# A change to a kernel

A Trainium2 kernel in Tile. Each change is traced through the code before it is run; then its result is given, and at the end why.

## The inputs

From the reference program:

~~~python
D_MODEL = 1024
BATCH = 1
SEQ = 128
DEPTH = 2
DEC_BATCH = 1
DEC_SEQ = 512
PAST_LEN = 128
GRID_W = 64
N_MOD = 9
D_FF = 2816
EPS = 1e-6
POOL_GROUPS = 4
POOL_GW = 64
POOL_W = POOL_GROUPS * POOL_GW
POOL_WINDOWS = (2, 4, 8, 16)
SGU_GROUPS = 4
SGU_GW = 64
SGU_W = SGU_GROUPS * SGU_GW
CHUNK = 128
MLA_HEADS = 8
QK_NOPE = 64
QK_ROPE = 32
V_HEAD = 64
Q_LORA = 256
KV_LORA = 128
MLA_W = MLA_HEADS * V_HEAD
ROPE_THETA = 10000.0
Q_BLOCK = 128
CONV_W = 256
CONV_K = 3
N_BRANCH = 4
IN_WIDTHS = (POOL_W, SGU_W, SGU_W, Q_LORA, KV_LORA, QK_ROPE, CONV_W, CONV_W, CONV_W)
IN_SPLITS = tuple(int(v) for v in np.cumsum(IN_WIDTHS)[:-1])
D_IN = int(sum(IN_WIDTHS))
kernel_name = 'hybrid_diffusion_parallel_mixer_step'
_drawn_inputs = setup_inputs
def setup_inputs(seed: int = 0) -> dict:
    key = jax.random.key(seed)
    ks = iter(jax.random.split(key, 40))
    def nrm(shape, scale):
        return jax.random.normal(next(ks), shape, jnp.float32) * scale
    def gain(shape):
        return 1.0 + nrm(shape, 0.02)
    D, L = D_MODEL, DEPTH
    return {
        'x_prompt': nrm((BATCH, SEQ, D), 1.0),
        'x_sample': nrm((DEC_BATCH, DEC_SEQ, D), 1.0),
        'cache_ckv': nrm((DEC_BATCH, DEPTH, PAST_LEN, KV_LORA), 1.0),
        'cache_krope': nrm((DEC_BATCH, DEPTH, PAST_LEN, QK_ROPE), 1.0),
        'c': nrm((DEC_BATCH, D), 1.0),
        'c_ctx': nrm((D,), 1.0),
        'w_mod': nrm((L, D, N_MOD * D), 0.5 * D ** -0.5),
        'b_mod': nrm((L, N_MOD * D), 0.01),
        'g_pre': gain((L, 3, D)),
        'g_post': gain((L, 3, D)),
        'w_ffn_gu': nrm((L, 2, D, 2 * D_FF), D ** -0.5),
        'w_ffn_dn': nrm((L, 2, D_FF, D), D_FF ** -0.5),
        'w_in': nrm((L, D, D_IN), D ** -0.5),
        'w_pool': nrm((L, POOL_GROUPS, POOL_GW, POOL_GW), POOL_GW ** -0.5),
        'pool_scale': gain((L, POOL_W)),
        'g_sgu': gain((L, SGU_W)),
        'w_sgu': nrm((L, SGU_GROUPS, CHUNK, CHUNK), CHUNK ** -0.5),
        'b_sgu': 1.0 + nrm((L, SGU_GROUPS, CHUNK), 0.01),
        'g_q': gain((L, Q_LORA)),
        'w_uq': nrm((L, Q_LORA, MLA_HEADS * (QK_NOPE + QK_ROPE)), Q_LORA ** -0.5),
        'g_kv': gain((L, KV_LORA)),
        'w_ukv': nrm((L, KV_LORA, MLA_HEADS * (QK_NOPE + V_HEAD)), KV_LORA ** -0.5),
        'conv_w': nrm((L, CONV_K, CONV_W), CONV_K ** -0.5),
        'w_br_pool': nrm((L, POOL_W, D), POOL_W ** -0.5),
        'w_br_sgu': nrm((L, SGU_W, D), SGU_W ** -0.5),
        'w_br_mla': nrm((L, MLA_W, D), MLA_W ** -0.5),
        'w_br_conv': nrm((L, CONV_W, D), CONV_W ** -0.5),
        'w_gate': nrm((L, D, N_BRANCH * D), D ** -0.5),
        'b_gate': nrm((L, N_BRANCH * D), 0.01),
        'w_o': nrm((L, D, D), D ** -0.5),
    }
def setup_inputs(seed=0):
    import zlib
    import numpy as np
    out = dict(_drawn_inputs(seed))
    spreads = {}
    factors = {'cache_ckv': 8.0,
     'cache_krope': 8.0,
     'b_mod': 2.977,
     'g_post': 5.329,
     'pool_scale': 8.0,
     'g_sgu': 8.0,
     'b_sgu': 8.0,
     'g_q': 8.0,
     'g_kv': 2.87,
     'b_gate': 8.0}
    for name, (base, spread) in spreads.items():
        noise = np.random.default_rng([zlib.crc32(name.encode()), seed]).standard_normal(out[name].shape)
        drawn = base * np.exp(spread * noise) if base else spread * noise
        out[name] = __import__('jax').numpy.asarray(drawn.astype(out[name].dtype))
    for name, factor in factors.items():
        out[name] = (out[name] * factor).astype(out[name].dtype)
    return out
~~~

## The kernel

This version passes the check below. Parts that the changes do not touch are left out, as marked.

~~~python
from contextlib import ExitStack
import numpy as np
import concourse.bass as bass
import concourse.tile as tile
from concourse import mybir
from concourse.masks import make_identity
F32 = mybir.dt.float32
F32R = mybir.dt.float32r
BF16 = mybir.dt.bfloat16
I32 = mybir.dt.int32
AF = mybir.ActivationFunctionType
ALU = mybir.AluOpType
AX = mybir.AxisListType
P = 128
DEPTH = 2
D = 1024
KC = 8
TP = 128
TS = 512
T = TP + TS
HW = T // 2
# ... lines 22 to 26 left out
HK = KC // 2 * P
# ... lines 28 to 31 left out
PADW = 672
PO, SO = 8, 152
PTW = 5 * 256
WN = max(4 * NK + 2 * 1152 + 2 * PTW + T, 6 * T + 7 * PADW, 8 * T + 2 * 1280)
# ... lines 36 to 45 left out
class Task:
    def __init__(self, name, fn, units=(), side=0, gen=(None, 0), ahead=2, flush=True):
        self.name, self.fn, self.units, self.side, self.gen, self.ahead = name, fn, units, side, gen, ahead
        self.flush = flush
class Piece:
    def __init__(self, kind, gate, up, env):
# ... lines 52 to 58 stand in the diff
        self.n = 0
    def nm(self, s):
        self.n += 1
        return f"{s}_{self.n}"
    def setup(self):
        tc, nc, ctx, a = self.tc, self.nc, self.ctx, self.a
        pool = lambda name, bufs, **kw: ctx.enter_context(tc.tile_pool(name=name, bufs=bufs, **kw))
# ... lines 66 to 91 left out
        self.d_sc = self.dram.tile([P, 2, D], F32, name="d_sc")
        self.d_x = self.dram.tile([P, KC, T], F32, name="d_x")
        self.d_f = self.dram.tile([KC, P, T], F32, name="d_f")
        self.d_acc = self.dram.tile([KC, P, T], F32, name="d_acc")
    def ps(self):
        return self.psum.tile([P, 2, 512], F32, tag="ps", name=self.nm("ps"))
    def t3(self):
        return self.tp.tile([P, HW], F32, tag="t3", name=self.nm("t3"), bufs=5)
    def t6(self):
        return self.tp.tile([P, T], F32, tag="t6", name=self.nm("t6"), bufs=4)
    def s6(self):
        return self.tp.tile([P, T], F32, tag="s6", name=self.nm("s6"), bufs=3)
    def slot(self, s, dt):
        return self.slots.tile([P, KC, T], dt, tag=s, name=self.nm("slot" + s))
    def unit_tile(self, small, w, dt, tag):
        if small:
            return self.sp.tile([P, 256], dt, tag="s" + tag, name=self.nm("s" + tag),
                                bufs=2 if tag == "raw" else 3)[:, :w]
        return self.wp.tile([P, 1024], dt, tag=tag, name=self.nm(tag))[:, :w]
    def advance(self, small, upto, later=None):
# ... lines 112 to 115 left out
        if small and self.sp is None:
            return
        while st["split"] < min(n, upto):
            self.fetch(small)
            r = st["raw"].pop(0)
            if isinstance(r, Piece):
                st["out"].append(self.make_piece(r))
                st["split"] += 1
# ... lines 124 to 126 left out
            lo = self.unit_tile(small, w, F32R, "wl")
            if later is None:
                self.split(h, lo, r)
            else:
                nc.scalar.copy(h, r)
                later.append(lambda h=h, lo=lo, r=r: nc.vector.tensor_sub(lo, r, h.bitcast(F32)))
            st["out"].append((h, lo))
            st["split"] += 1
    def fetch(self, small):
        st = self.streams[small]
        while st["dma"] < min(st["limit"], st["split"] + (2 if small else 3)):
            ap = st["plan"][st["dma"]]
            if isinstance(ap, Piece):
                if ap.kind == "b":
                    e = ap.env
                    e["g"] = self.unit_tile(False, 2 * HK, F32, "raw")
                    e["u"] = self.fp.tile([P, 2 * HK], F32, tag="ru", name=self.nm("ru"), bufs=2)
                    self.nc.sync.dma_start(e["g"], ap.gate)
                    self.nc.sync.dma_start(e["u"], ap.up)
# ... lines 146 to 149 left out
            self.nc.sync.dma_start(r, ap)
            st["raw"].append(r)
            st["dma"] += 1
    def make_piece(self, p):
        nc = self.nc
        e = p.env
# ... lines 156 to 178 stand in the diff
    def flush(self):
        later, self.later = self.later, []
        for f in later:
            f()
    def run(self, tasks):
        self.later = []
        small = lambda u: not isinstance(u, Piece) and u.shape[-1] <= 256
        self.streams = [dict(plan=[u for t in tasks for u in t.units if small(u) == k],
                             dma=0, split=0, get=0, raw=[], out=[]) for k in (False, True)]
# ... lines 188 to 191 left out
        for t in tasks:
            ws = []
            for u in t.units:
                st = self.streams[small(u)]
                st["get"] += 1
                self.advance(small(u), st["get"])
                ws.append(st["out"].pop(0))
            if t.units:
                for k in (True, False):
                    self.advance(k, self.streams[k]["get"] + t.ahead)
            if t.flush:
# ... lines 203 to 211 stand in the diff
        for k in range(n):
            (sh, sl), (mh, ml) = sts[k], mvs[k]
            nc.tensor.matmul(out, sh, mh, start=(k == 0), stop=False)
            nc.tensor.matmul(out, sh, ml, start=False, stop=False)
            nc.tensor.matmul(out, sl, mh, start=False, stop=(k == n - 1))
    def proj(self, ps, w, nk, mv, halves=(0, 1), k0=0, first=True, last=True):
        self.projs([(ps, w)], nk, mv, halves, k0, first, last)
    def projs(self, pw, nk, mv, halves, k0=0, first=True, last=True, hook=None):
        mh, ml = mv
        nc = self.nc
        for k in range(nk):
            if hook is not None:
                hook(k)
            ws = slice(k * P, (k + 1) * P)
            for ps, (wh, wl) in pw:
                for i, (st, m) in enumerate(((wh, mh), (wl, mh), (wh, ml))):
                    for hf in halves:
                        nc.tensor.matmul(ps[:, hf, :HW], st[:, ws], m[:, k0 + k, hf * HW:(hf + 1) * HW],
                                         start=(first and k == 0 and i == 0),
                                         stop=(last and k == nk - 1 and i == 2))
    def rsqrt(self, y, src, v, tmp, scale, v2=lambda t: t):
        nc = self.nc
        k = LN2 * 2.0 ** -23
        nc.scalar.activation(v2(v), src, AF.Identity, bias=self.eps[:], scale=scale)
        nc.scalar.activation(tmp, v.bitcast(I32), AF.Exp, bias=self.rsb[:, 1:2], scale=-k)
        nc.scalar.activation(y, v.bitcast(I32), AF.Exp, bias=self.rsb[:, 0:1], scale=-0.5 * k)
        yield
        nc.vector.scalar_tensor_tensor(tmp, tmp, -0.5, v, op0=ALU.mult, op1=ALU.mult)
        nc.vector.scalar_tensor_tensor(y, tmp, 1.5 + 1.67e-4, y, op0=ALU.add, op1=ALU.mult)
        nc.vector.scalar_tensor_tensor(tmp, y, -0.5, v, op0=ALU.mult, op1=ALU.mult)
        nc.vector.tensor_mul(tmp, tmp, y)
        nc.vector.scalar_tensor_tensor(y, tmp, 1.5, y, op0=ALU.add, op1=ALU.mult)
        yield
    def rms_steps(self, y, ssq, scale):
        nc = self.nc
        n = ssq.shape[-1]
        ps = self.ps()
        for i in range(n // HW):
            nc.tensor.matmul(ps[:, i, :HW], self.ones, ssq[:, i * HW:(i + 1) * HW], start=True, stop=True)
        if n == HW:
            return self.rsqrt(y, ps[:, 0, :HW], self.t3(), self.t3(), scale)
        return self.rsqrt(y, ps[:, :, :HW], self.t6(), self.t6(), scale,
                          lambda t: t.rearrange("p (a b) -> p a b", a=2))
    def rms_r(self, y, ssq, scale):
        for _ in self.rms_steps(y, ssq, scale):
            pass
    def cond_silu(self):
        self.sc = self.fp.tile([P, 2, D], F32, tag="sc", name=self.nm("sc"))
        self.nc.sync.dma_start(self.sc, self.d_sc)
    def mods(self, todo, bufs=2):
        nc, a = self.nc, self.a
        loads = []
        def load(i):
            if i < len(todo):
                l, s, c = todo[i]
                wm = self.fp.tile([P, D], F32, tag="wm", name=self.nm("wm"), bufs=bufs)
                nc.sync.dma_start(wm, a["w_mod"][l, s * KC + c])
                loads.append(wm)
        for i in range(bufs - 1):
            load(i)
        yield
        for i, (l, s, c) in enumerate(todo):
            load(i + bufs - 1)
# ... lines 275 to 281 stand in the diff
            if c == KC - 1:
                self.section_done(l, s)
            yield
    def section_done(self, l, s):
        nc = self.nc
        which, st = s % 3, s // 3
        m = self.mod[l][:, s * KC:(s + 1) * KC, :]
        if which == 1:
            g = self.par[l][:, C_GPRE + st * KC:C_GPRE + (st + 1) * KC]
            for j in range(2):
                nc.vector.scalar_tensor_tensor(self.co[l][:, st, :, j], m[:, :, j], 1.0, g,
                                               op0=ALU.add, op1=ALU.mult)
        elif which == 2:
            g = self.par[l][:, C_GPOST + st * KC:C_GPOST + (st + 1) * KC]
            for j in range(2):
                nc.vector.scalar_tensor_tensor(self.co[l][:, 3 + st, :, j], m[:, :, j],
                                               0.5 if st == 1 else 0.25, g,
                                               op0=ALU.mult, op1=ALU.mult)
    def segs(self, hf):
        return ((0, TP, 0), (TP, HW, 1)) if hf == 0 else ((HW, T, 1),)
    def chain(self, hf, ahead, kind, post=None, pre=None, out=None):
# ... lines 303 to 307 left out
        def scaled(src, c, r):
            if c >= KC:
                return None
            t = self.t3()
            nc.gpsimd.tensor_mul(t, src[:, c, s], r)
            return t
        def square(c, q):
            nc.scalar.activation(acc if c == 0 else q, self.x[:, c, s], AF.Square)
            if c:
                (nc.vector if ahead or c % 4 == 0 else nc.gpsimd).tensor_add(acc, acc, q)
        if post is not None:
# ... lines 319 to 321 left out
            self.rms_r(r1, self.ssq[:, s], 0.25 / D)
            solo = lambda c: pre is None and not ahead and c in (0, 3)
# ... lines 324 to 358 left out
        def first(c):
# ... lines 360 to 399 left out
    def evac_branch(self, ps, c, hf, prev):
# ... lines 401 to 407 left out
        def squares():
            if c == 0:
                nc.scalar.activation(ssq[:, s], f[:, c, s], AF.Square)
            else:
                q = self.t3()
# ... lines 413 to 415 left out
    def boundary(self, prev, cur, post, pre):
        tasks = []
        def begin():
            prev["tail_begin"]()
            self.ssq, self.acc, self.R = self.s6(), self.s6(), self.s6()
            self.hn = prev["hn"]() if prev["hn"] is not None else None
            for hf in (0, 1):
                self.gens[hf] = self.chain(hf, hf == fst, kind, post, pre, self.a["y"] if pre is None else None)
        def switch():
            prev["end"]()
            if pre is not None:
                self.h = self.hn
                cur["switch"]()
        def finish():
            for _ in self.gens[snd]:
                pass
            if cur is not None:
                cur["begin"]()
        kind = prev["kind"] + (cur["kind"] if cur is not None else "")
        fst, snd = (0, 1) if kind in ("MF", "F") else (1, 0)
        tasks.append(Task("b_begin", begin))
# ... lines 437 to 439 left out
        steps = STEPS["tail " + kind]
        for mk, n in zip(tail, steps):
            t = mk(snd)
            t.gen = (fst, n)
            tasks.append(t)
        tasks.append(Task("b_switch", switch, gen=(fst, 99)))
        if cur is None:
            tasks.append(Task("b_fin", finish))
            return tasks
        tasks.append(cur["pair"](fst, snd))
        steps = STEPS["head " + kind]
        for mk, n in zip(cur["head"][2:], steps):
            t = mk(fst)
            t.gen = (snd, n)
            tasks.append(t)
        tasks.append(Task("b_fin", finish))
        rest = [cur["pair"](snd, None)] + [mk(snd) for mk in cur["head"][2:]]
# ... lines 457 to 471 stand in the diff
            self.side = None
# ... lines 473 to 478 stand in the diff
            self.gens["sums"] = sums()
        def tail_begin():
            self.f = self.slot(self.fs, F32)
            self.x = self.slot(self.xs, F32)
            fst = slice(HW, T)
# ... lines 484 to 486 left out
            for c in range(KC):
                nc.gpsimd.dma_start(self.f[:, c, fst], self.d_f[c][:, fst])
            src = a["x"] if first else self.d_x
            nc.gpsimd.dma_start(self.x[:, :, fst], src[:, :, fst])
            for c in range(KC):
                nc.gpsimd.dma_start(self.f[:, c, snd], self.d_f[c][:, snd])
            nc.gpsimd.dma_start(self.x[:, :, snd], src[:, :, snd])
        def sums():
            sa, sb = (self.slots.tile([P, 4, KC // 2, HW], F32R, tag=t, name=self.nm("s")) for t in (self.xs, self.fs))
            S["S"] = [(sa[:, i], sb[:, i]) for i in range(4)]
            one, two = slice(0, HW), slice(HW, T)
            f = lambda t: t.bitcast(F32)
            dve = nc.vector
            for k in range(KC // 2):
                a1, a2, s31, s24 = (self.t6() for _ in range(4))
                for d, c in ((a1, k), (a2, KC // 2 + k)):
                    nc.gpsimd.tensor_add(d, f(self.h[0][:, c, :]), f(self.h[1][:, c, :]))
                dve.tensor_sub(s31[:, two], a1[:, two], a2[:, two])
                dve.tensor_sub(s31[:, one], a1[:, one], a1[:, two])
                dve.tensor_sub(s24[:, one], s31[:, two], a1[:, one])
                dve.tensor_add(s24[:, two], a2[:, one], s24[:, one])
                yield
                v = lambda t: t.rearrange("p (a b) -> p a b", a=2)
                for i, t in ((2, s24), (0, s31)):
# ... lines 511 to 517 stand in the diff
                more = isinstance(self.streams[False]["plan"][got], Piece)
                ahead = lambda n: self.advance(False, got + (n if more else max(1, n - 1)))
                xx, zy = self.ps(), self.ps()
                X, Z, Y = xx[:, 0, :HW], zy[:, 0, :HW], zy[:, 1, :HW]
                S3, S1, S2, S4 = S["S"]
                quarter = lambda r, k: [x[:, k * KC // 2:(k + 1) * KC // 2, r * HW:(r + 1) * HW] for x in self.h]
                def product(o, a, w, part, new):
                    n = KC // 2
                    for k in range(n):
                        ws = slice(part * HK + k * P, part * HK + (k + 1) * P)
# ... lines 528 to 568 stand in the diff
                    pass
            self.side = None
            self.ph.close()
        def gate_out(jj, ps, halves):
            t = S["t", jj, halves] = self.t6()
            for v, p in self.views(t, ps, halves):
                nc.scalar.activation(v, p, AF.Tanh, scale=0.5)
                nc.vector.scalar_tensor_tensor(v, v, 1.0, p, op0=ALU.add, op1=ALU.mult)
        def up_out(jj, ps, halves):
            t = S["t", jj, halves]
            for v, p in self.views(t, ps, halves):
                nc.vector.tensor_mul(v, v, p)
            s = slice(halves[0] * HW, (halves[-1] + 1) * HW)
            h, lo = (x[:, jj, s] for x in S["act"])
            self.later.append(lambda: self.split(h, lo, t[:, s]))
        def new_act(j):
            if S.get("part") != j:
# ... lines 586 to 605 stand in the diff
                p0, p1 = self.ps(), self.ps()
                self.projs([(p0, w0), (p1, w1)], KC, self.h, (hf,),
                           hook=lambda k: self.step(snd, snd is not None and k == KC // 2))
# ... lines 609 to 618 stand in the diff
            head.append(lambda hf, j=j: gate(j, j, (hf,)))
            head.append(lambda hf, j=j: up(j, j, (hf,)))
        mid = []
        if first:
            def first_fn(*ws):
                p = [self.ps() for _ in ws]
                self.projs(list(zip(p, ws)), KC, self.h, (0, 1), hook=self.first_hook)
                self.advance(False, 5)
                self.st.close()
                begin()
                self.gens["sums"] = sums()
                new_act(0)
                gate_out(0, p[0], (0, 1))
# ... lines 632 to 641 stand in the diff
                if j >= NJ - ntail:
                    tail.append(lambda hf, j=j, jj=jj: gate(j, jj, (hf,)))
                    tail.append(lambda hf, j=j, jj=jj: up(j, jj, (hf,)))
# ... lines 645 to 683 stand in the diff
        if len(halves) == 2:
            return [(t.rearrange("p (a b) -> p a b", a=2), ps[:, :, :HW])]
        hf = halves[0]
        return [(t[:, hf * HW:(hf + 1) * HW], ps[:, hf, :HW])]
    def mixer(self, l):
        a, nc = self.a, self.nc
        par = self.par[l]
        iu = {n: a["w_in"][l, i] for i, n in enumerate(IN_UNITS)}
        M = {}
        dve, act, pool = nc.vector, nc.scalar, nc.gpsimd
        two = lambda t: t.rearrange("p (a b) -> p a b", a=2)
        def switch():
            self.ph = ExitStack()
            M["p"] = self.ph.enter_context(self.tc.tile_pool(name=self.nm("mix"), bufs=1))
            self.sp = M["p"]
            self.streams[True]["limit"] = len(self.streams[True]["plan"]) * (l + 1) // DEPTH
            M["Z"] = M["p"].tile([P, WN], F32, tag="W", name=self.nm("Z"))
        def begin():
            pool.dma_start(self.d_x, self.x)
            sa = M["A"] = self.slots.tile([P, KC * T], F32, tag=self.xs, name=self.nm("sa"))
# ... lines 704 to 706 left out
            sb = self.slots.tile([P, KC * T], F32R, tag=self.fs, name=self.nm("sb"))
# ... lines 708 to 711 left out
            M["uc"] = M["p"].tile([P, TP], F32, tag="uc", name=self.nm("uc"))
            for b in (0, 3):
                M["br", b] = [M["p"].tile([P, 2, T], F32R, tag=f"br{b}{i}", name=self.nm("br")) for i in range(2)]
            M["ck"], M["kr"] = sa[:, 0:NK], sa[:, NK:2 * NK]
            self.gens["norms"] = norms()
            pool.dma_start(M["ck"][:, TP:TP + 128], a["c_ckv"][l])
            pool.dma_start(M["kr"][64:96, TP:TP + 128], a["c_kr"][l])
        def raw_out(name, o, ps, hf):
            s = slice(hf * HW, (hf + 1) * HW)
            Z = M["Z"]
            act.copy(Z[:, o + s.start:o + s.stop], ps[:, hf, :HW])
            sq = {"ckv": 0, "cq0": T, "cq1": T}.get(name)
            if sq is not None:
                d = Z[:, Z_SQ + sq + s.start:Z_SQ + sq + s.stop]
                if name == "cq1":
                    q = self.t3()
# ... lines 728 to 732 left out
            def fn(w):
                ps = self.ps()
                self.proj(ps, w, KC, self.h, (hf,))
                raw_out(name, o, ps, hf)
            return Task("in_" + name, fn, (iu[name],))
        def pair(hf, snd):
            def fn(w0, w1):
                p0, p1 = self.ps(), self.ps()
                self.projs([(p0, w0), (p1, w1)], KC, self.h, (hf,),
                           hook=lambda k: self.step(snd, snd is not None and k == KC // 2))
                raw_out("ckv", Z_KV, p0, hf)
                raw_out("kr", Z_KR, p1, hf)
# ... lines 745 to 756 left out
            def fn(w):
                ps = self.ps()
                self.proj(ps, w, KC, self.h, (hf,))
                x = zp_buf(cc)
                if hf == 1:
                    pads(x)
                for d, sl in padded(x, hf):
                    act.copy(x[:, d], ps[:, hf, sl])
# ... lines 765 to 769 left out
        def norms():
            Z, ck, kr = M["Z"], M["ck"], M["kr"]
# ... lines 772 to 794 left out
        def rope(dst, src, segs, eng=dve):
            t1, t2 = self.t6(), self.t6()
# ... lines 797 to 805 left out
        def windows(cc):
            x = zp_buf(cc)
            s1, s2, ic = (M["Z"][:, Z_T + i * PADW:Z_T + (i + 1) * PADW] for i in range(3))
            pool.dma_start(ic, a["icnt"][cc])
            pool.tensor_add(s1[:, 1:PADW], x[:, 0:PADW - 1], x[:, 1:PADW])
            if cc == 0:
                pool.tensor_add(s2[64:128, 2:PADW - 1], s1[64:128, 1:PADW - 2], s1[64:128, 3:PADW])
            else:
                pool.tensor_add(s2[:, 2:PADW - 1], s1[:, 1:PADW - 2], s1[:, 3:PADW])
                pool.tensor_add(s1[:, 4:PADW - 3], s2[:, 2:PADW - 5], s2[:, 6:PADW - 1])
                pool.tensor_add(s2[64:128, 8:PADW - 7], s1[64:128, 4:PADW - 11], s1[64:128, 12:PADW - 3])
            lo, hi = PO, PADW - PO
            pool.tensor_mul(ic[0:64, lo:hi], s1[0:64, lo:hi], ic[0:64, lo:hi])
            pool.tensor_mul(ic[64:128, lo:hi], s2[64:128, lo:hi], ic[64:128, lo:hi])
# ... lines 820 to 826 left out
        def pool_out(cc):
            def fn(w):
                ps = self.ps()
                d = [M["br", 0][i][:, cc:cc + 1, :] for i in range(2)]
                self.proj(ps, [x[:, cc * P:(cc + 1) * P] for x in w], 1, d)
                gain = par[:, C_PSC + cc:C_PSC + cc + 1]
                h, lo = (two(x[:, 0, :]) for x in d)
                act.activation(h, ps[:, :, :HW], AF.Identity, scale=gain)
                dve.scalar_tensor_tensor(lo, ps[:, :, :HW], gain, h.bitcast(F32), op0=ALU.mult, op1=ALU.subtract)
# ... lines 836 to 839 left out
            def fn(w):
                hs = (0, 1) if hf is None else (hf,)
                ps = self.ps()
                self.proj(ps, w, KC, self.h, hs)
                for k in hs:
                    for d, sl in padded(None, k):
                        act.copy(conv_buf(0)[:, d], ps[:, k, sl])
            return Task("in_zc", fn, (iu[f"zc{cc}"],), gen=("norms", n))
        def in_zx(cc, hf, n=0):
            def fn(w):
                hs = (0, 1) if hf is None else (hf,)
                ps = self.ps()
                self.proj(ps, w, KC, self.h, hs)
                z, x = conv_buf(0), conv_buf(1)
                if hf != 0:
                    pads(x)
                for k in hs:
                    for d, sl in padded(None, k):
                        dve.tensor_mul(x[:, d], z[:, d], ps[:, k, sl])
                if hf == 1:
                    return
                y = z
                lo, hi = PO, PADW - PO
                tap = lambda k: par[:, C_CONV + k * 2 + cc:C_CONV + k * 2 + cc + 1]
                dve.tensor_scalar_mul(y[:, lo:hi], x[:, lo - 1:hi - 1], tap(0))
                dve.scalar_tensor_tensor(y[:, lo:hi], x[:, lo:hi], tap(1), y[:, lo:hi],
                                         op0=ALU.mult, op1=ALU.add)
                dve.scalar_tensor_tensor(y[:, lo:hi], x[:, lo + 1:hi + 1], tap(2), y[:, lo:hi],
                                         op0=ALU.mult, op1=ALU.add)
# ... lines 869 to 879 left out
        def att_begin():
            W = M["p"].tile([P, WN], F32R, tag="W", name=self.nm("W"))
# ... lines 882 to 901 left out
        def gate(c, i):
            def fn(w):
                ps = self.ps()
                self.proj(ps, w, KC, self.h)
                G[c, i] = t = self.t6()
                act.activation(two(t), ps[:, :, :HW], AF.Tanh, scale=0.5,
                               bias=self.bg[:, l, i * KC + c:i * KC + c + 1])
            return Task("mgate", fn, (a["w_gate"][l, i, c],))
# ... lines 910 to 945 left out
            def fn(w):
                ps = self.ps()
                self.proj(ps, w, 2, M["cqn"])
                qf = self.t6()
                act.copy(two(qf)[0:64], ps[0:64, :, :HW])
                rope(qf, ps[:, :, :HW], ((0, 0, T),))
                self.split(M["q"][0], M["q"][1], qf[0:96])
            return Task("a_q", fn, (a["w_att"][l, hp][:, e * 256:(e + 1) * 256],))
        def a_k(hp):
            def fn(w):
                wh, wl = w
                ps = self.ps()
                for hf in range(2):
                    s = slice(hf * NK // 2, (hf + 1) * NK // 2)
                    self.mm3(ps[:, hf, :NK // 2], [(wh, wl)], [(M["ckvT"][0][:, s], M["ckvT"][1][:, s])])
                for e in range(2):
                    src = ps[64 * e:64 * e + 64, :, :NK // 2]
                    khv, klv = (two(x)[0:64] for x in M["kt"][e])
                    act.copy(khv, src)
                    dve.tensor_sub(klv, src, khv.bitcast(F32))
            return Task("a_k", fn, (a["w_att"][l, hp][:, 512:640],))
        def a_v(hp):
            def fn(w):
                wh, wl = w
                for tl0, n in ((0, 4), (4, 2)):
                    ps = self.ps()
                    pv = ps.rearrange("p a (b c) -> p (a b) c", c=256)
                    for i in range(n):
                        s = slice((tl0 + i) * P, (tl0 + i + 1) * P)
                        self.mm3(pv[:, i, :P], [(M["ckvT"][0][:, s], M["ckvT"][1][:, s])], [(wh, wl)])
                    for e in range(2):
                        vh, vl = (x[:, tl0:tl0 + n, 128 * e:128 * e + 64] for x in M["v"])
                        src = pv[:, 0:n, 64 * e:64 * e + 64]
                        act.copy(vh, src)
                        dve.tensor_sub(vl, src, vh.bitcast(F32))
# ... lines 981 to 996 left out
        def a_score(hp, e, part):
            def fn():
                qh, ql = M["q"]
                kh, kl = M["kt"][e]
                pt = pts(part)
                todo = []
                for qi in range(2):
                    ps = self.ps()
                    b = TP + (2 * part + qi) * P
                    qs = slice(b, b + P)
                    for hf in range(2):
                        s = slice(TP + hf * HW, TP + (hf + 1) * HW)
                        self.mm3(ps[:, hf, :HW], [(qh[:, qs], ql[:, qs])], [(kh[:, s], kl[:, s])])
                    todo.append((pt[qi], ps[:, :, :HW]))
                if part == 0:
                    ps = self.ps()
                    self.mm3(ps[:, 0, :TP], [(qh[:, :TP], ql[:, :TP])], [(kh[:, :TP], kl[:, :TP])])
                    todo.append((pt[2], ps[:, 0, :TP]))
                softmax(todo)
            return Task("a_score", fn)
        def a_tr(hp, e, part):
            def fn():
                pt = pts(part)
                pth, ptl = M["PT"]
                for j0, n in ((0, 3), (3, 2)):
                    ps = self.ps()
                    pv = ps.rearrange("p a b -> p (a b)")
                    for j in range(j0, j0 + n):
                        for qi in range(2):
                            o = (j - j0) * 256 + qi * P
                            nc.tensor.transpose(pv[:, o:o + P], pt[qi][:, j * P:(j + 1) * P], self.ident)
                    w = n * 256
                    outs = [(pth[:, j0 * 256:j0 * 256 + w], ptl[:, j0 * 256:j0 * 256 + w], pv[:, :w])]
                    if j0 and part == 0:
                        nc.tensor.transpose(pv[:, w:w + P], pt[2], self.ident)
                        outs.append((*M["PC"], pv[:, w:w + P]))
                    for h, lo, src in outs:
                        act.copy(h, src)
                    for h, lo, src in outs:
                        dve.tensor_sub(lo, src, h.bitcast(F32))
            return Task("a_tr", fn)
        def a_pv(hp, e, part):
            def fn():
                pth, ptl = M["PT"]
                vh, vl = M["v"]
                vs = slice(64 * e, 64 * e + P)
                ps = self.ps()
                self.mm3(ps[:, 0, :256], [(vh[:, j + 1, vs], vl[:, j + 1, vs]) for j in range(5)],
                         [(pth[:, j * 256:(j + 1) * 256], ptl[:, j * 256:(j + 1) * 256]) for j in range(5)])
                rows = slice(64 * e, 64 * e + 64)
                b = TP + part * 256
                if part == 0:
                    self.mm3(ps[:, 1, :P], [(vh[:, 0, vs], vl[:, 0, vs])],
                             [M["PC"]])
                act.copy(M["att"][rows, hp, b:b + 256], ps[rows, 0, :256])
                if part == 0:
                    act.copy(M["att"][rows, hp, 0:TP], ps[rows, 1, :P])
            return Task("a_pv", fn)
        fill = []
# ... lines 1056 to 1062 stand in the diff
        steps = [(hp, e, part) for hp in range(4) for e in range(2) for part in range(2)]
        mid += [a_k(0), a_q(0, 0), Task("in_u", lambda w: in_u(w, 0), (iu["u0"],)), a_v(0), fill.pop(0)]
        mid.append(a_score(*steps[0]))
        for n, (hp, e, part) in enumerate(steps):
            f = fill[2 * n:2 * n + 2]
            mid += f[:1]
            mid.append(a_tr(hp, e, part))
            nxt = steps[n + 1] if n + 1 < len(steps) else None
            if nxt:
                keys = nxt[2] == 1 and nxt[1] == 1 and nxt[0] < 3
                mid.append(a_score(*nxt))
            mid += f[1:] if nxt else [Task("in_u", lambda w: in_u(w, 1), (iu["u1"],))]
            if nxt and keys:
                mid.append(a_k(nxt[0] + 1))
            mid.append(a_pv(hp, e, part))
            if nxt and nxt[2] == 1 and n + 2 < len(steps):
                mid.append(a_q(*steps[n + 2][:2]))
            if e == 1 and part == 1 and hp < 3:
                mid.append(a_v(hp + 1))
# ... lines 1082 to 1086 left out
        def in_u(w, cc):
            ps = self.ps()
            self.proj(ps, w, KC, self.h)
            if cc:
                act.copy(two(u_parts(1)[0][1]), ps[:, :, :HW])
                return
            c, s = (p[1] for p in u_parts(0))
            act.copy(c, ps[:, 0, :TP])
            act.copy(s[:, 0:HW - TP], ps[:, 0, TP:HW])
            act.copy(s[:, HW - TP:], ps[:, 1, :HW])
        def att_end():
            W = M["p"].tile([P, WN], F32R, tag="W", name=self.nm("W"))
# ... lines 1099 to 1101 left out
            for i in range(4):
                self.split(M["br", 2][0][:, i, :], M["br", 2][1][:, i, :], M["att"][:, i, :])
        def in_v(w0, w1):
# ... lines 1105 to 1121 left out
            for i in range(5):
                s, r = slice(i * 256, (i + 1) * 256), st[:, 1, i:i + 1]
                h, lo = (x[:, s] for x in M["vn"])
# ... lines 1125 to 1179 left out
            def fn(w):
                ps = self.ps()
                self.proj(ps, w, KC, M["mh"], (hf,))
                self.evac_branch(ps, c, hf, False)
# ... lines 1184 to 1190 left out
    def build(self):
# ... lines 1192 to 1195 left out
        self.side = None
        def start():
            self.st = ExitStack()
            sp = self.st.enter_context(self.tc.tile_pool(name="st", bufs=1))
# ... lines 1200 to 1250 left out
            def dot(s, c, j):
                junk = sp.tile([P, D], BF16, tag="junk", name=self.nm("junk"), bufs=1)
# ... lines 1253 to 1264 left out
            def squares():
                sums = (acc, self.s6())
                for c in range(KC):
                    q = sums[c] if c < 2 else self.t6()
                    nc.scalar.activation(q, self.x[:, c, :], AF.Square)
                    if c > 1:
                        nc.vector.tensor_add(sums[c % 2], sums[c % 2], q)
                nc.vector.tensor_add(acc, *sums)
            def hi(c):
                h = hs[c] = self.t6()
                nc.gpsimd.tensor_mul(h, self.x[:, c, :], r)
                for b, e, cd in ((0, TP, 0), (TP, T, 1)):
                    nc.scalar.activation(h[:, b:e], h[:, b:e], AF.Identity, bias=mod[:, c, cd:cd + 1],
                                         scale=co[:, 0, c, cd:cd + 1])
                nc.scalar.copy(self.h[0][:, c, :], h)
            def lo(c):
                nc.vector.tensor_sub(self.h[1][:, c, :], hs.pop(c), self.h[0][:, c, :].bitcast(F32))
            squares()
            silu()
            rs = self.rms_steps(r, acc, 1.0 / D)
            next(rs)
# ... lines 1286 to 1288 left out
            next(rs)
            def hook(k):
# ... lines 1291 to 1300 left out
                if 0 <= k + 1 < KC:
                    lo(k + 1)
                if k == KC - 1:
                    nc.sync.dma_start(self.d_sc, sc)
            hook(-3)
            hook(-2)
            for f in subs:
                f()
# ... lines 1309 to 1316 stand in the diff
        for l in range(DEPTH):
            for st in range(3):
                if st == 1:
                    m = self.mixer(l)
                    cur = dict(kind="M", head=m["head"], pair=m["pair"], mid=m["mid"], tail=m["tail"],
                               switch=m["switch"], begin=m["begin"],
                               tail_begin=m["tail_begin"], end=m["end"], between=m["between"], hn=lambda m=m: m["M"]["mh"])
                else:
# ... lines 1325 to 1331 stand in the diff
                prev, pl = cur, (l, st)
        tasks += self.boundary(prev, None, pl, None)
        self.run(tasks)
def body(tc, a):
    with ExitStack() as ctx:
        with tc.manual_schedule():
# ... lines 1338 to 1354 left out
def _icnt_table():
    t = np.zeros((2, P, PADW), np.float32)
    for g, w in enumerate((2, 4, 8, 16)):
# ... lines 1358 to 1442 left out
~~~

## The check

Each version is built for the chip and then run in the instruction-level simulator with its race detector on. The run must end, and the outputs must be finite and agree with the reference within bounds. A version can fail by a data race, a semaphore race, a deadlock, NaN or inf, wrong values, a read of memory that it has not written, or a refusal by the build. The simulator fills memory that was never written with NaN and refuses most reads of bytes that still belong to an earlier tile. Tile gives a tile its slot at its first write; tiles of one tag take their slots in the order in which the code first writes them, while other ready work may be reordered; a deadlock over slots is found when the kernel is built.

## Change 1, to the kernel above

~~~diff
--- before.py
+++ after.py
@@ -52,7 +52,7 @@
         self.kind, self.gate, self.up, self.env = kind, gate, up, env
 def pieces(gate, up):
     env = {}
-    return tuple(Piece(k, gate, up, env) for k in ("b", "2", "u", "g"))
+    return tuple(Piece(k, gate, up, env) for k in ("b", "t", "u", "4"))
 class Kernel:
     def __init__(self, tc, ctx, a):
         self.tc, self.nc, self.ctx, self.a = tc, tc.nc, ctx, a
@@ -156,23 +156,28 @@
         g, u = e["g"], e["u"]
         one, two = slice(0, HK), slice(HK, 2 * HK)
         add = nc.gpsimd.tensor_add
-        if p.kind == "2":
+        if p.kind == "4":
             h, lo = (self.fp.tile([P, HK], F32R, tag=t, name=self.nm(t)) for t in ("wh2", "wl2"))
-            self.split(h, lo, e["t2"])
+            self.split(h, lo, g[:, two])
             return h, lo
+        if p.kind == "b":
+            t = e["t"] = self.fp.tile([P, 2 * HK], F32, tag="wt", name=self.nm("wt"))
+            add(t[:, one], g[:, one], u[:, one])
+            add(t[:, two], t[:, one], u[:, two])
+            add(u[:, one], u[:, one], u[:, two])
         h = self.unit_tile(False, 2 * HK, F32R, "wh")
         lo = self.unit_tile(False, 2 * HK, F32R, "wl")
-        self.split(h, lo, u if p.kind == "u" else g)
+        self.split(h, lo, {"b": g, "t": e["t"], "u": u}[p.kind])
         if p.kind == "b":
-            t2 = e["t2"] = self.fp.tile([P, HK], F32, tag="wt", name=self.nm("wt"))
-            add(g[:, one], g[:, one], u[:, one])
-            add(t2, g[:, one], u[:, two])
-            add(u[:, one], u[:, one], u[:, two])
-            add(g[:, two], g[:, two], t2)
+            add(g[:, two], g[:, two], e["t"][:, two])
         return h, lo
     def split(self, h, lo, src):
         self.nc.scalar.copy(h, src)
         self.nc.vector.tensor_sub(lo, src, h.bitcast(F32))
+    def mod_steps(self, n):
+        for _ in range(n):
+            if self.side is not None:
+                next(self.side, None)
     def step(self, name=None, k=0):
         for _ in range(k):
             next(self.gens[name], None)
@@ -203,9 +208,7 @@
                 self.flush()
             self.step(*t.gen)
             t.fn(*ws)
-            for _ in range(t.side):
-                if self.side is not None:
-                    next(self.side, None)
+            self.mod_steps(t.side)
     def mm3(self, out, sts, mvs):
         nc = self.nc
         n = len(sts)
@@ -275,7 +278,7 @@
             wm = loads.pop(0)
             ch = s * KC + c
             for j in range(2):
-                junk = self.fp.tile([P, D], BF16, tag="junk", name=self.nm("junk"), bufs=1)
+                junk = self.t6().bitcast(BF16)[:, :D]
                 nc.vector.tensor_tensor_reduce(
                     junk, wm, self.sc[:, j, :], 0.5, self.par[l][:, C_BMOD + ch:C_BMOD + ch + 1],
                     ALU.mult, ALU.add, self.mod[l][:, ch, j:j + 1])
@@ -457,15 +460,15 @@
         for i, t in enumerate(rest):
             tasks.append(t)
             if i in cur["between"]:
-                n, more = cur["between"][i]
-                t.gen = ("norms", n)
+                name, n, more = cur["between"][i]
+                t.gen = (name, n)
                 tasks += more
         return tasks
     def ffn(self, l, st, mod_todo, first=False):
         a, nc = self.a, self.nc
         wg = a["w_gu"][2 * l + st // 2]
         wd = a["w_dn"][2 * l + st // 2]
-        S = {}
+        S, sides = {}, {}
         def begin():
             self.ph = ExitStack()
             self.fp = self.ph.enter_context(self.tc.tile_pool(name=self.nm("ffn"), bufs=1))
@@ -473,6 +476,7 @@
             if mod_todo:
                 self.cond_silu()
                 self.side = self.mods(mod_todo)
+                next(self.side)
             S["act"] = None
         def spill():
             nc.gpsimd.dma_start(self.d_x, self.x)
@@ -511,7 +515,7 @@
                     self.split(sa[:, i:i + 2, k, :], sb[:, i:i + 2, k, :], v(t))
                 yield
         def block(j, jj):
-            def fn(wb, w2, wu, wg2):
+            def fn(wb, wt, wu, w4):
                 if jj == 0:
                     new_act(j)
                 got = self.streams[False]["get"]
@@ -528,41 +532,41 @@
                         for i, (x, y) in enumerate(((0, 0), (1, 0), (0, 1))):
                             nc.tensor.matmul(o, w[x][:, ws], a[y][:, k, :], start=(new and k == 0 and i == 0),
                                              stop=(k == n - 1 and i == 2), skip_group_check=not new)
-                t, u = self.t6(), self.t6()
+                t, u = self.t6(), self.t3()
                 one, two = slice(0, HW), slice(HW, T)
-                k1, k2, k5 = self.t3(), self.t3(), self.t3()
+                k2, k5 = self.t3(), self.t3()
                 product(X, quarter(0, 0), wb, 0, True)
-                nc.scalar.copy(k1, X)
+                nc.scalar.copy(Z, X)
                 self.flush()
-                product(Z, quarter(0, 1), wb, 1, True)
-                nc.vector.tensor_add(t[:, one], k1, Z)
+                product(Y, S1, wt, 0, True)
+                nc.scalar.copy(k5, Y)
+                product(X, S2, wt, 1, False)
+                nc.scalar.copy(k2, X)
+                product(Z, quarter(0, 1), wb, 1, False)
                 ahead(1)
-                if self.side is not None:
-                    next(self.side, None)
-                product(X, S2, w2, 0, False)
-                nc.scalar.copy(k2, X)
                 e1, e2 = self.t3(), self.t3()
-                nc.scalar.activation(e1, t[:, one], AF.Tanh, scale=0.5)
-                nc.vector.scalar_tensor_tensor(t[:, one], e1, 1.0, t[:, one], op0=ALU.add, op1=ALU.mult)
-                product(Y, S1, wg2, 0, True)
-                nc.scalar.copy(k5, Y)
+                nc.scalar.activation(e1, Z, AF.Tanh, scale=0.5)
+                nc.vector.scalar_tensor_tensor(t[:, one], e1, 1.0, Z, op0=ALU.add, op1=ALU.mult)
                 product(X, S3, wu, 0, False)
-                nc.vector.tensor_sub(u[:, two], k5, X)
+                nc.vector.tensor_sub(u, k5, X)
                 ahead(2)
+                self.mod_steps(sides[j])
                 product(Y, S4, wu, 1, False)
-                nc.vector.tensor_sub(u[:, one], Y, k2)
-                nc.vector.tensor_mul(t[:, one], t[:, one], u[:, one])
+                nc.vector.tensor_sub(Y, Y, k2)
+                nc.vector.tensor_mul(t[:, one], t[:, one], Y)
                 ahead(3)
-                product(X, quarter(1, 1), wg2, 1, False)
+                product(X, quarter(1, 1), w4, 0, False)
                 nc.scalar.activation(e2, X, AF.Tanh, scale=0.5)
                 nc.vector.scalar_tensor_tensor(t[:, two], e2, 1.0, X, op0=ALU.add, op1=ALU.mult)
-                nc.vector.tensor_mul(t[:, two], t[:, two], u[:, two])
+                nc.vector.tensor_mul(t[:, two], t[:, two], u)
                 h, lo = (x[:, jj, :] for x in S["act"])
                 self.later.append(lambda: self.split(h, lo, t))
                 if not more:
                     self.flush()
                 ahead(4)
-            return Task("block", fn, pieces(wg[j, 0], wg[j, 1]), ahead=0, flush=False)
+            t = Task("block", fn, pieces(wg[j, 0], wg[j, 1]), ahead=0, flush=False)
+            t.j = j
+            return t
         def end():
             if self.side is not None:
                 for _ in self.side:
@@ -586,20 +590,20 @@
                 S["part"] = j
                 S["act"] = [self.fp.tile([P, max(PARTS), T], F32R, tag=f"act{i}", name=self.nm("act"))
                             for i in range(2)]
-        def gate(j, jj, halves, side=0):
+        def gate(j, jj, halves):
             def fn(w):
                 if jj == 0:
                     new_act(j)
                 ps = self.ps()
                 self.proj(ps, w, KC, self.h, halves)
                 gate_out(jj, ps, halves)
-            return Task("gate", fn, (wg[j, 0],), side)
-        def up(j, jj, halves, side=0):
+            return Task("gate", fn, (wg[j, 0],))
+        def up(j, jj, halves):
             def fn(w):
                 ps = self.ps()
                 self.proj(ps, w, KC, self.h, halves)
                 up_out(jj, ps, halves)
-            return Task("up", fn, (wg[j, 1],), side)
+            return Task("up", fn, (wg[j, 1],))
         def pair(hf, snd):
             def fn(w0, w1):
                 new_act(0)
@@ -609,10 +613,6 @@
                 gate_out(0, p0, (hf,))
                 up_out(0, p1, (hf,))
             return Task("pair", fn, (wg[0, 0], wg[0, 1]), ahead=1)
-        def load_f(c):
-            if c < KC:
-                t = S["f", c] = self.s6()
-                nc.sync.dma_start(t, self.d_f[c])
         nhead = 0 if first else NHEAD
         head = []
         for j in range(nhead):
@@ -632,10 +632,10 @@
                 up_out(0, p[1], (0, 1))
                 gate_out(1, p[2], (0, 1))
             mid.append(Task("first", first_fn, (wg[0, 0], wg[0, 1], wg[1, 0]), ahead=0))
-            mid.append(up(1, 1, (0, 1), 1))
+            mid.append(up(1, 1, (0, 1)))
         tail = []
         ntail = 2
-        j0 = 0
+        j0 = before = 0
         for part, nj in enumerate(PARTS):
             for jj in range(nj):
                 j = j0 + jj
@@ -645,39 +645,42 @@
                 elif part:
                     mid.append(block(j, jj))
                 elif j >= (2 if first else nhead):
-                    mid.append(gate(j, jj, (0, 1), 1))
-                    mid.append(up(j, jj, (0, 1), 1))
+                    mid.append(gate(j, jj, (0, 1)))
+                    mid.append(up(j, jj, (0, 1)))
+                    if first:
+                        mid[-1].gen = mid[-2].gen = ("sums", 1)
             if part == len(PARTS) - 1:
                 break
             for c in range(KC):
                 def dn(w, c=c, part=part, nj=nj):
                     ps = self.ps()
-                    if part and c == 0:
-                        load_f(0)
-                        load_f(1)
                     self.proj(ps, w, nj, S["act"])
+                    t = self.s6()
+                    nc.scalar.copy(t.rearrange("p (a b) -> p a b", a=2), ps[:, :, :HW])
                     if part == 0:
-                        t = self.s6()
+                        nc.gpsimd.dma_start(self.d_f[c], t)
                     else:
-                        t = S.pop(("f", c))
-                    tv = t.rearrange("p (a b) -> p a b", a=2)
-                    if part == 0:
-                        nc.scalar.copy(tv, ps[:, :, :HW])
-                    else:
-                        nc.vector.tensor_add(tv, tv, ps[:, :, :HW])
-                        load_f(c + 2)
-                    nc.gpsimd.dma_start(self.d_f[c], t)
-                mid.append(Task("down", dn, (wd[c][:, j0 * P:(j0 + nj) * P],), 1, gen=("sums", int(part == 0))))
+                        nc.gpsimd.dma_start(self.d_f[c], t, accum_op=ALU.add)
+                mid.append(Task("down", dn, (wd[c][:, j0 * P:(j0 + nj) * P],), gen=("sums", int(part == 0))))
             j0 += nj
+            before = before or len(mid)
         def dn2(c, hf):
             def fn(w):
                 ps = self.ps()
                 self.proj(ps, w, PARTS[-1], S["act"], (hf,))
                 self.evac_branch(ps, c, hf, True)
             return Task("down2", fn, (wd[c][:, j0 * P:NJ * P],))
-        for t in mid:
-            if t.name in ("gate", "up"):
-                t.side += 1
+        room = {"gate": 1.4, "up": 1.4, "down": 1.0, "block": 1.0}
+        rooms = [room.get(t.name, 0.0) * (0.5 if t.name == "down" and i < before else 1.0) for i, t in enumerate(mid)]
+        done, n = 0.0, 0
+        for t, x in zip(mid, rooms):
+            done += x
+            k = int(len(mod_todo) * done / sum(rooms) + 0.5) - n
+            n += k
+            if t.name == "block":
+                sides[t.j] = k
+            else:
+                t.side = k
         tail += [lambda hf, c=c: dn2(c, hf) for c in range(KC)]
         return head, pair, mid, tail, begin, end, spill, tail_begin
     def views(self, t, ps, halves):
@@ -1056,7 +1059,8 @@
         for c in range(KC):
             for i in (0, 3):
                 fill += [gate(c, i), branch(c, i)]
-        between = {3: (1, []), 4: (1, [Task("windows", lambda: windows(0))]), 5: (1, []), 6: (1, [])}
+        between = {3: ("norms", 1, []), 4: ("norms", 1, [Task("windows", lambda: windows(0))]),
+                   5: ("norms", 1, []), 6: ("norms", 1, [])}
         mid = [conv_out(0, 2), in_zc(1, None, 1), Task("pooling", lambda: pooling(0)), in_zx(1, None, 1),
                Task("windows", lambda: windows(1)), pool_out(0), conv_out(1, 1), Task("pooling", lambda: pooling(1)),
                fill.pop(0), pool_out(1), Task("att_begin", att_begin)]
@@ -1309,8 +1313,8 @@
             hook(-1)
             self.first_hook = hook
         sec = lambda l, r: [(l, s, c) for s in r for c in range(KC)]
-        todo = {(0, 0): sec(0, range(2, 8)), (0, 2): sec(0, (8,)) + sec(1, range(0, 5)), (1, 0): sec(1, range(5, 9)),
-                (1, 2): []}
+        todo = {(0, 0): sec(0, range(2, 8)), (0, 2): sec(0, (8,)) + sec(1, range(0, 3)), (1, 0): sec(1, range(3, 8)),
+                (1, 2): sec(1, (8,))}
         nop = lambda: None
         tasks = [Task("start", start)]
         prev = None
@@ -1325,7 +1329,7 @@
                     head, pair, mid, tail, begin, end, spill, back = self.ffn(l, st, todo[l, st], prev is None)
                     cur = dict(kind="F", head=head, pair=pair, mid=mid, tail=tail,
                                switch=begin, begin=spill, tail_begin=back, end=end,
-                               between={}, hn=None)
+                               between={i: ("sums", 1, []) for i in range(3, 9)}, hn=None)
                 if prev is not None:
                     tasks += self.boundary(prev, cur, pl, (l, st))
                 tasks += cur["mid"]
~~~

### Trace

1. Hunks in order.
 - `pieces`: kinds "b","2","u","g" become "b","t","u","4".
 - `make_piece`: tag "wt" grows from [P, HK] to [P, 2*HK]; "wh2"/"wl2" now hold `g[:, two]`. `mod_steps` is new, and `run` uses it.
 - `mods`: `junk` moves from its own 2 KiB tag to a `t6` slot viewed as BF16.
 - `boundary`: `between` carries a generator name. `begin` primes the side generator.
 - `block`: product order changes, Z is seeded by ScalarE, `u` becomes a `t3`, `k1` goes, Y is updated in place.
 - `gate`/`up` lose `side`, and `load_f` goes. First-ffn gates and ups step "sums".
 - `dn`: later parts use `accum_op=ALU.add` into `d_f`. Side steps are spread by `room`.
 - `between` for "norms" is renamed, `todo` is redistributed, and the F blocks get "sums" in 3..8.

2. Weights. Old contents: b=(g1,g2), "2"=g1+u1+u2, u=(u1+u2,u2), g=(g1+u1, g2+g1+u1+u2). New: `add(t[:, one], g[:, one], u[:, one])` gives g1+u1, and `add(t[:, two], t[:, one], u[:, two])` gives g1+u1+u2 before `u[:, one]` is overwritten. The split of kind "b" reads the original `g`, and only then does `add(g[:, two], g[:, two], e["t"][:, two])` run. "4" splits g2+g1+u1+u2. All four values match. The dict evaluates `e["t"]` for "b" as well, after its assignment.

3. Products. X: q00·g1, + S2·wt part 1, copied to k2, + S3·wu part 0, + q11·w4 part 0. Old wg2 part 1 started at column HK; `w4` is HK wide, so part 0 reads columns 0..511. Y: S1·wt part 0, copied to k5, + S4·wu part 1. `u` = k5 − X, and Y − k2 is the old `u[:, one]`. The gate half is X(q00·g1) + q01·g2, now accumulated in Z. The algebra is unchanged.

4. Does the seed survive? `nc.scalar.copy(Z, X)` precedes `product(Z, quarter(0, 1), wb, 1, False)`, whose matmuls have no start. The Trainium skill (PSUM) says ScalarE writes leave `has_written` alone: such a matmul adds where the bit is set and overwrites where it is clear. The bits under Z's 320 columns must therefore be set by earlier tenants.
 - A `ps` tile is [P,2,512] F32, two whole banks: Z in bank 0, Y in bank 1. Eight banks allow at most four such tiles.
 - Blocks exist only for `elif part:`, after eight part-0 `dn` tasks. Each calls `self.proj(ps, w, nj, S["act"])` with both halves, starting and writing columns 0..319 in both banks on 128 partitions. Rotating over at most four slots, they cover every one.
 - Earlier short groups (a_pv with 256 columns, the 128-column score) are all before that.
 - Inside a block, X starts and writes 320 columns of bank 0, and Y does so in bank 1. Neither clears the bank under Z. A slot used as xx keeps its bank-1 bits.
 - Middle and last blocks, and those after later downs, inherit the same state. The bits are set on all 320 columns, so the seed is added to.

5. Does the Y start, issued between the seed and Z's product, clear Z's bits? The zero region is one 2 KiB bank; Y is `zy[:, 1, :HW]`, the other bank. It does not. `skip_group_check=not new` covers Z. Tile orders the copy before the Z matmuls (same bank, same tile), and X's S2 product after the copy that reads X.

6. Operands. The ScalarE copy PSUM to PSUM is fp32. `scalar_tensor_tensor(t[:, one], e1, 1.0, Z, ...)` has one PSUM tensor input. `tensor_sub(Y, Y, k2)` and `tensor_mul(t[:, one], t[:, one], Y)` have one each, and Y is a 4-byte write. All are legal.

7. Weight slots. Three kinds still use "wh"/"wl", now b, t, u. Does an ahead call want a slot before its old reader is traced? `ahead(1)` follows Z (last wb read); `ahead(2)` follows both wt products; `ahead(3)` follows S4 (wu); `ahead(4)` follows w4. Before the first block, a `dn` with ahead=2 holds its own wh plus b and t: three, as any ordinary task with ahead=2 holds. With `more` false the requests are 1,1,2,3, each behind a finished tile. "wt" of the next block is first written at `ahead(1)`, after this block's split and g add. "raw" and "ru" keep their last readers.

8. `t3`, five slots: k5, k2, e1, u, e2 in write order, five in all, none held into the next block.

9. `t6`, four slots. `sums` takes a1, a2, s31, s24 in step A and keeps s31, s24 until step B. Can A meet a live gate tile? In the first ffn, `mid[-1].gen = mid[-2].gen` puts A on a gate and B on the matching up, starting at gate 2; `up(1, ...)` has no step. The flush before A has traced the previous up's split, so 0+4 live. After A the gate adds t, and `junk` makes s31+s24+t+junk = 4. The second junk follows the first, whose only accessor is done; slots come from a free pool. At up, B allocates none. No fifth live tile appears.

10. In the boundaries, rest[0] is pair, rest[3] is gate 2, rest[4] up 2: again A on gates. `rest` has 2·NHEAD−1 entries, so an even number of steps is taken whatever NHEAD is, and the `dn` tasks finish the remainder. `gens["sums"]` is set by `spill`, called in `finish` before `rest`, when both halves of `self.h` are complete. The spill DMA of x is traced before S takes its slot. In the first ffn, x is reloaded from `a["x"]`.

11. `junk`: 640 F32 is 1280 BF16, and `[:, :D]` takes 1024. The bitcast changes element size, which no printed line did before; it is suitable if the view scales its last dimension. Space: "wt" adds 2 KiB per partition, the removed "junk" returns 2 KiB.

12. Side schedule. `next(self.side)` in `begin` consumes the load yield, leaving one next per item. At the last task done/sum is 1, so n = len(mod_todo), and every `section_done` is traced before the tail. `sides[j]` is filled before `run`. Needs: the boundary after (0,2) uses section 8 and layer-1 sections 0,1, present; after (1,0) sections 2,3,4, with 2 from (0,2) and 3,4 from (1,0); after (1,1) sections 5,6,7, present; the final one uses 8, from (1,2). That ffn now allocates "sc" and "wm", as the other ffns already do.

13. `dn` accumulation. Part 0 writes each `d_f[c]` plainly, part 1 adds to the same bytes. The Trainium skill allows accumulate only from GpSimd, which issues it, and warns that an accumulate beside another access loses writes unless the earlier semaphore is awaited. `d_f` is a DRAM pool tile, so the overlapping write is tracked and waited for; `tail_begin` reads it the same way. Each element is named once. Old additions came in the same part order.

14. Weighing. No fault follows. The riskiest access is the accumulate onto ScalarE-written Z, closed by the eight two-half `dn` projections and by no later start on less than 320 columns. Remaining doubt lies in the resizing bitcast and in how the simulator treats such an accumulation. A pass is forecast.

Verdict before the run: it passes the check (chance of passing: 77 in 100).

### Result

The version passed the check. It also gave the right result on a Trainium2 chip.

## Why change 1 passed

A near version read memory that it had not written, or went out of bounds:

~~~text
RuntimeError: Attempt to read data for sbuf tensor co1_93 (id: 15) accessed memory that's uninitialized
~~~

From that version to this one:

~~~diff
--- before.py
+++ after.py
@@ -477,4 +477,5 @@
                 self.cond_silu()
                 self.side = self.mods(mod_todo)
+                next(self.side)
             S["act"] = None
         def spill():
~~~

The side schedule has no slack. `k = int(len(mod_todo) * done / sum(rooms) + 0.5) - n` hands out exactly `len(mod_todo)` steps over `mid`. `mods` yields once after its first loads, before any item, and then once per item. `next(self.side)` in `begin` takes that extra yield, so the last item, and its `section_done`, is traced before the tail.

Without it the last item, with `c == KC - 1`, waits for the drain in `end()`, which `switch` calls only after the tail tasks have stepped the first chain. The new `todo` makes this matter in `(1, 2): sec(1, (8,))`. Section 8 has `which == 2` and writes `self.co[l][:, 3 + st, :, j]` of layer 1, the post gain of the final boundary. The near version's message names `co1_93`, uninitialized, which fits. The message does not name the reading instruction, so likely it is the final chain, whose `co` lines are left out. In the other ffns the late item is section 7 of layer 0, or 2 or 7 of layer 1, and the drain still comes before its use.

The rule is from the code: a generator with n items and one priming yield needs n+1 steps before the first reader.

The trace in hindsight. Step 12 decided it: it counts the load yield, one `next` per item, and every `section_done` before the tail, and lists which sections the boundary after (0,2) and each later one need.

Step 14 ranked the ScalarE-seeded Z as riskiest, while the near version broke at the count of step 12. The result settles the doubts on the resizing bitcast (step 11) and on accumulation onto the copied Z (step 4): both the simulator and the chip gave right values. Steps 7 and 12 rest partly on left-out lines, the buffer counts of "wh"/"wl" and the chain's reads of `co`.

To carry over. When generator steps are redistributed to an exact count and work moves next to its consumer, count the priming yield too, and check that the last item's write is traced before the first read, not just before a later drain.
